# A change to a kernel

A Trainium2 kernel in raw Bass. Each change is traced through the code before it is run; then its result is given, and at the end why.

## The inputs

From the reference program:

~~~python
D_MODEL = 2048
BATCH = 1
SEQ = 256
DEPTH = 1
DEC_BATCH = 8
DEC_SEQ = 1
PAST_LEN = 2048
PAGE_SIZE = 128
N_META = 16
N_HEADS = 8
DK = D_MODEL // 16
DV = D_MODEL // N_HEADS
D_CONV = D_MODEL
CONV_W = 3
D_FF = 11 * D_MODEL // 4
CHUNK = 128
EPS = 1e-6
D_IN_PROJ = 4 * D_CONV + 2 * N_HEADS * DK + 3 * N_HEADS * DV + 2 * N_HEADS
kernel_name = 'hybrid_shortconv_mlstm_decoder_step'
_drawn_inputs = setup_inputs
def setup_inputs(seed: int = 0) -> dict:
    key = jax.random.key(seed)
    ks = jax.random.split(key, 20)
    def nrm(k, shape, scale):
        return jax.random.normal(k, shape, jnp.float32) * scale
    return {
        'x_prompt': nrm(ks[0], (BATCH, SEQ, D_MODEL), 1.0),
        'x_sample': nrm(ks[1], (DEC_BATCH, DEC_SEQ, D_MODEL), 1.0),
        'state_mlstm_C': nrm(ks[2], (DEPTH, DEC_BATCH, N_HEADS, DK, DV), DK ** -0.5),
        'state_mlstm_n': nrm(ks[3], (DEPTH, DEC_BATCH, N_HEADS, DK), DK ** -0.5),
        'state_mlstm_m': nrm(ks[4], (DEPTH, DEC_BATCH, N_HEADS), 1.0),
        'state_shortconv': nrm(ks[5], (DEPTH, DEC_BATCH, CONV_W - 1, D_CONV), 0.5),
        'state_ffnconv': nrm(ks[6], (DEPTH, DEC_BATCH, CONV_W - 1, 2 * D_FF), 0.5),
        'meta_tokens': nrm(ks[7], (N_META, D_MODEL), 1.0),
        'norm1_g': 1.0 + nrm(ks[8], (DEPTH, D_MODEL), 0.02),
        'w_in': nrm(ks[9], (DEPTH, D_MODEL, D_IN_PROJ), D_MODEL ** -0.5),
        'b_if': jnp.concatenate([nrm(ks[10], (DEPTH, N_HEADS), 0.1),
                                 3.0 + nrm(ks[11], (DEPTH, N_HEADS), 0.5)], axis=-1),
        'w_shortconv': nrm(ks[12], (DEPTH, CONV_W, D_CONV), CONV_W ** -0.5),
        'w_out': nrm(ks[13], (DEPTH, D_MODEL, D_MODEL), D_MODEL ** -0.5),
        'norm2_g': 1.0 + nrm(ks[14], (DEPTH, D_MODEL), 0.02),
        'w_up': nrm(ks[15], (DEPTH, D_MODEL, 2 * D_FF), D_MODEL ** -0.5),
        'w_ffconv': nrm(ks[16], (DEPTH, CONV_W, 2 * D_FF), CONV_W ** -0.5),
        'w_down': nrm(ks[17], (DEPTH, D_FF, D_MODEL), D_FF ** -0.5),
        'norm_f_g': 1.0 + nrm(ks[18], (D_MODEL,), 0.02),
    }
def setup_inputs(seed=0):
    import zlib
    import numpy as np
    out = dict(_drawn_inputs(seed))
    spreads = {}
    factors = {'norm2_g': 2.904, 'norm_f_g': 2.826}
    for name, (base, spread) in spreads.items():
        noise = np.random.default_rng([zlib.crc32(name.encode()), seed]).standard_normal(out[name].shape)
        drawn = base * np.exp(spread * noise) if base else spread * noise
        out[name] = __import__('jax').numpy.asarray(drawn.astype(out[name].dtype))
    for name, factor in factors.items():
        out[name] = (out[name] * factor).astype(out[name].dtype)
    return out
~~~

## The kernel

This version passes the check below. Parts that the changes do not touch are left out, as marked.

~~~python
import numpy as np
import concourse.bass as bass
from concourse import mybir
from contextlib import ExitStack
def hybrid_decoder_step(nc, ins, outs, scratch_rows, scratch_v, scratch_q):
    f32, f32r = mybir.dt.float32, mybir.dt.float32r
    ALU, ACT = mybir.AluOpType, mybir.ActivationFunctionType
    (x_prompt, x_sample, state_C, state_n, state_m, state_sconv, state_fconv, meta, norm1_g,
     w_in, b_if, w_sconv, w_out, norm2_g, w_up, w_fconv, w_down, norm_f_g) = ins
    (y_prompt, y_sample, p_C, p_n, p_m, p_sconv, p_fconv,
     s_C, s_n, s_m, s_sconv, s_fconv) = outs
    P = 128
    D = w_in.shape[1]
    NMETA = meta.shape[0]
    SEQ = x_prompt.shape[1]
    NS = x_sample.shape[0]
    H = state_C.shape[2]
    DK, DV = state_C.shape[3], state_C.shape[4]
    DFF = w_down.shape[1]
    EPS = 1e-6
    KSCALE = DK ** -0.5
    KT = D // P
    FT = DFF // P
    TP = NMETA + SEQ
    NT = TP + NS
    CW = w_sconv.shape[1]
    C0 = NMETA - 2 * (CW - 1)
    M0 = NMETA - (CW - 1)
    NCU = NT - C0
    NM = NT - M0
    PM = TP - M0
    NF = NT - NMETA
    MW = (NM + 3) // 4 * 4
    T2 = TP - 2 * P
    TL = NT - 2 * P
    NLAST = CW - 1 + NS
    OU, OC, OB = 0, D, 2 * D
    OQ = 3 * D
    OK = OQ + H * DK
    OV = OK + H * DK
    OO = OV + H * DV
    OIF = OO + H * DV
    OGA = OIF + 2 * H
    OGB = OGA + D
    GS = P // NS
    JG = DK // GS
    QC = DV + 8
    PB = 6 * KT + CW * 2 * FT + 8
    KU = 8
    RING = 4
    HST = 5
    PST = 6
    CH = 2
    FC = FT // CH
    DOWN_UNITS = ((0, 8), (8, 8), (16, FC - 16))
    HEAD_U = 32
    U_B = H * HEAD_U
    U_C = U_B + 2 * KT
    U_CH = 4 * FC + 3 * KT
    S_B = U_B // 2
    S_C = S_B + KT
    S_CH = 2 * FC + KT
    U_END = U_C + CH * U_CH
    R_EM, R_ES, R_DEC, R_W, RW = PM, 2 * PM, 2 * PM + NS, 2 * PM + 2 * NS, 2 * PM + 3 * NS
# ... lines 65 to 67 left out
    WG = W2 + T2
    WN = WG + 3
    Q2P, Q3P, Q4P = 32, 64, 96
    TK = Q3P + T2
    GF = 32
    Q = 32
    NQ = P // Q
    FR = NS * (CW - 1) * 2 * FT
    WR = CW * 2 * FT
    whole = WR // Q * Q
    FB = (2 * FT + Q - 1) // Q
    LAST = 16 * (4 * NQ + 2)
    GR = GF + H
    GL = 2 * GF
    GM = GL + GR
    ctx = ExitStack()
    with ctx:
        def sb(name, shape, dt=f32):
            return ctx.enter_context(nc.sbuf_tensor(name, shape, dt))
        def sem(name):
            return ctx.enter_context(nc.semaphore(name))
        xres = sb("xres", [P, KT, NT])
# ... lines 90 to 94 left out
        ident = sb("ident", [P, P])
        ones = sb("ones", [P, P])
# ... lines 97 to 107 left out
        acc = sb("acc", [P, NM])
# ... lines 109 to 113 left out
        REGION = (nc.sbuf_usable_end - base - 64) // 32 * 32
        sb("region", [P, REGION // 4])
        cursor = [0]
        def at(name, shape, dt=f32):
            size = int(np.prod(shape[1:])) * 4
            size = (size + 31) // 32 * 32
            t = nc.alloc_sbuf_tensor_at(name, shape, dt, offset=base + cursor[0])
            cursor[0] += size
            assert cursor[0] <= REGION, (name, cursor[0])
            return t
        HEAD = (2 * KT * MW * 4 - 2 * KT * NM * 4 + 511) // 512 * 512 + 2 * KT * NM * 4
# ... lines 125 to 223 left out
        sqs = at("sqs", [P, NM])
        cursor_co = cursor[0]
        co = at("co", [P, NLAST, Q])
        cursor[0] = cursor_co + NLAST * FB * Q * 4
        rm2 = at("rm2", [P, NM])
        rt2 = at("rt2", [P, NM])
        zs = at("zs", [P, 2, NM])
        cz = at("cz", [P, 2, NF])
        sg = at("sg", [P, NF])
        gg = at("gg", [P, NF])
        hid = at("hid", [P, NF])
        x3 = at("x3", [P, 2, NF])
        xg3 = at("xg3", [P, 2, 2 * P])
        rfs = at("rfs", [P, 9])
        each = at("each", [NS, P])
        rs = at("rs", [P, 1])
        rf, rfm, rfr = rfs[:, 0:3], rfs[:, 3:6], rfs[:, 6:9]
        cursor[0] += (448 - cursor[0]) % 512
        hh_b = cursor[0]
        fx = at("fx", [P, FR // Q, Q])
        fct = at("fct", [P, NS, CW - 1, 2 * FT])
        tmp_f = at("tmp_f", [P, 2 * FT, NS])
        wfx = at("wfx", [P, WR // Q + 1, Q])
        hh_end = cursor[0]
        cursor[0] = 0
        hl = at("hl", [P, FC, NF], f32r)
        cursor[0] = hh_b
# ... lines 251 to 258 left out
        bank = [ctx.enter_context(nc.psum_tensor(f"strip{i}", [P, 512], f32)) for i in range(RING)]
        aux = [ctx.enter_context(nc.psum_tensor(f"aux{i}", [P, 512], f32)) for i in range(4)]
# ... lines 261 to 296 left out
        h_step, hs_step, n_step = sem("h_step"), sem("hs_step"), sem("n_step")
        dec_done, kv_ready, c_updated, sacc_step = sem("dec_done"), sem("kv_ready"), sem("c_updated"), sem("sacc_step")
        cu_done, conv_step, a_done, ag_done, p_gate, b_done, mixed, mix_split = (
            sem("cu_done"), sem("conv_step"), sem("a_done"), sem("ag_done"), sem("p_gate"),
            sem("b_done"), sem("mixed"), sem("mix_split"))
        sig_a, sig_o, sig_b = sem("sig_a"), sem("sig_o"), sem("sig_b")
        sq_done, acc_done, x2g_step, acc_clear = (
            sem("sq_done"), sem("acc_done"), sem("x2g_step"), sem("acc_clear"))
        last_turned, r2_spread, r2_step, r2_root = (
            sem("last_turned"), sem("r2_spread"), sem("r2_step"), sem("r2_root"))
        fconv_step, sig_f, gg_done, hid_done, hid_split = (
            sem("fconv_step"), sem("sig_f"), sem("gg_done"), sem("hid_done"), sem("hid_split"))
        each_done, s_turned, x3_step, y_turned, y_copied, ssqf_done, rf_step, rf_root, y_done, y1_done = (
            sem("each_done"), sem("s_turned"), sem("x3_step"), sem("y_turned"), sem("y_copied"), sem("ssqf_done"), sem("rf_step"),
            sem("rf_root"), sem("y_done"), sem("y1_done"))
        up_turned, pads_clear = sem("up_turned"), sem("pads_clear")
        last_stored, up_stored, moved, stored = sem("last_stored"), sem("up_stored"), sem("moved"), sem("stored")
        x_bank = (bank[2], bank[3], aux[2], aux[3], aux[0], aux[1])
        block = ctx.enter_context(nc.Block())
        def used(u):
            return u + 1 + RING
        def out_of(s):
            return s + 1 + RING
        def col(c, j):
            return vecs[:, bass.ds(c * KT + j, 1)]
        @block.sync
        def _(sp):
            x_t = [(0, NMETA, P, x_prompt[0, 0:P - NMETA, :]),
                   (1, 0, P, x_prompt[0, P - NMETA:2 * P - NMETA, :]),
                   (2, 0, T2, x_prompt[0, 2 * P - NMETA:SEQ, :])]
            sp.sem_inc(lo_done, RING)
            def load_x(q):
                for j, a, b, src in x_t:
                    c = slice(q * D // 4, (q + 1) * D // 4)
                    sp.dma_start(x_tok[a:b, j, c], src[:, c]).then_inc(x_in[q], 16)
            def load(u, slot, src, kk):
                sp.wait_ge(lo_done, u + 1)
                sp.dma_start(w_raw[:, slot, 0:kk * P].rearrange("p (k n) -> p k n", k=kk),
                             src).then_inc(unit_landed[slot], 16)
# ... lines 336 to 339 left out
            def load_strip(u, i, view, c):
                for h in range(2):
                    load(u + h, (i + h) % RING, view[:, h * KU:(h + 1) * KU, bass.ds(c, P)], KU)
            def front(n):
                for s, c in enumerate((OQ + n * DK, OK + n * DK, OV + n * DV, OV + n * DV + P)):
                    load_strip(n * HEAD_U + 2 * s, 2 * s, w_in_v, c)
            def first_front():
                def first_unit(s, h, c):
                    load(2 * s + h, 2 * s + h, w_in_v[:, h * KU:(h + 1) * KU, c:c + P], KU)
                def third_unit(slot, c, h, done, value):
                    sp.wait_ge(done, value)
                    sp.dma_start(w_raw[:, slot, :].rearrange("p (k n) -> p k n", k=KU),
                                 w_in_v[:, h * KU:(h + 1) * KU, c:c + P]).then_inc(unit_landed[slot], 16)
# ... lines 353 to 378 left out
            def back(n):
                for jj in range(2):
                    for s, o in enumerate((OU, OC, OB, OGA, OO, OGB)):
                        load_strip(n * HEAD_U + 8 + 12 * jj + 2 * s, 2 * s, w_in_v, n * DV + o + jj * P)
# ... lines 383 to 403 left out
            for i, c in enumerate((slice(0, P), slice(P, D // 2), slice(D // 2, D))):
                sp.wait_ge(y_done, i + 1)
                sp.dma_start(y_prompt[0, 0:P, c], yt[:, 0, c]).then_inc(stored, 16)
            sp.wait_ge(y_done, 4)
            sp.dma_start(y_sample[:, 0, :].rearrange("b (m c) -> m b c", c=P), ys[:, :]).then_inc(stored, 16)
        @block.gpsimd
        def _(g):
            g.memset(ident[:, :], 0.0).then_inc(const_done, 1)
            g.memset(ones[:, :], 1.0).then_inc(const_done, 1)
            g.wait_ge(const_done, 2)
            g.affine_select(out=ident[:, :], in_=ident[:, :], compare_op=ALU.not_equal, fill=1.0,
                            base=0, pattern=[[-1, P]], channel_multiplier=1).then_inc(const_done, 1)
            g.memset(acc[:, :], 0.0).then_inc(const_done, 1)
            g.memset(msq[:, :], 1.0).then_inc(msq_clear, 1)
            g.memset(b_row[:, :], 0.0).then_inc(const_done, 1)
# ... lines 419 to 463 left out
            def spread(lo, n):
                return vecs[:, lo:lo + n].unsqueeze(2).broadcast_to([P, n, NS])
# ... lines 466 to 470 left out
            def conv_state():
                g.wait_ge(f_ready, 3)
                fcv = fct[:, :, :, :].rearrange("p b t f -> p t f b")
                g.tensor_tensor(pre_f[:, :, :], fcv[:, 0], spread(6 * KT, 2 * FT), ALU.mult).then_inc(pre_step, 1)
                g.wait_ge(pre_step, 3)
                g.tensor_tensor(tmp_f[:, :, :], fcv[:, 1], spread(6 * KT + 2 * FT, 2 * FT), ALU.mult)\
                 .then_inc(pre_step, 1)
                g.wait_ge(pre_step, 5)
                g.tensor_tensor(pre_f[:, :, :], pre_f[:, :, :], tmp_f[:, :, :], ALU.add).then_inc(pre_step, 1)
            dec = rb[:, R_DEC:R_DEC + NS]
            def back(n, first=False):
                s0 = n * 16
                j0 = n * 2
# ... lines 484 to 489 left out
                g.tensor_tensor(wsc[:, :], rb[:, R_W:R_W + NS], scale_t[:, :], ALU.mult).then_inc(wsc_done, 1)
                g.tensor_tensor(qkd[:, :, 2], dec, ones[:, 0:NS], ALU.mult).then_inc(qkd_done, 1)
                g.wait_ge(evacuated, out_of(s0 + 1))
                g.tensor_tensor(qkd[:, :, 0], q_t[:, PM:NM], ones[:, 0:NS], ALU.mult).then_inc(qkd_done, 1)
                g.wait_ge(wsc_done, n + 1)
                g.tensor_tensor(qkd[:, :, 1], tails[:, T2:T2 + NS], wsc[:, :], ALU.mult).then_inc(qkd_done, 1)
# ... lines 496 to 506 left out
                for jj in range(2):
# ... lines 508 to 513 left out
                    if jj == 0:
                        ps = n * PST
                        g.wait_ge(p_done, n + 1)
                        g.tensor_tensor(wx[:, Q1:PM], pt[:, Q1:PM], pt[:, W1:W2], ALU.add).then_inc(psum_step, 1)
                        g.tensor_tensor(wx[:, 0:Q1], pt[:, 0:Q1], ones[:, 0:Q1], ALU.mult).then_inc(psum_step, 1)
                        g.tensor_tensor(wx[:, PM:NM], q_t[:, PM:NM], sn[:, :], ALU.mult).then_inc(psum_step, 1)
                        g.wait_ge(psum_step, ps + 1)
                        g.tensor_tensor(wx[:, Q2:PM], wx[:, Q2:PM], pt[:, W2:WG], ALU.add).then_inc(psum_step, 1)
                        g.wait_ge(psum_step, ps + 4)
                        g.tensor_tensor(p_hi[:, :], wx[:, 0:NM], ones[:, 0:1].broadcast_to([P, NM]), ALU.mult).then_inc(psum_step, 1)
                        g.wait_ge(psum_step, ps + 5)
                        g.tensor_tensor(p_lo[:, :], wx[:, 0:NM], p_hi[:, :].bitcast(f32), ALU.subtract).then_inc(psum_step, 1)
                        g.wait_ge(vb_in, n * 32 + 32)
                        for jp in range(JG // 2):
# ... lines 528 to 531 left out
                            g.tensor_tensor(kv[:, :, :], vg[:, :].unsqueeze(1).broadcast_to([P, 2, DV]),
                                            kw_p.unsqueeze(2).broadcast_to([P, 2, DV]), ALU.mult).then_inc(kv_ready, 1)
                            g.wait_ge(kv_ready, n * (JG // 2) + (jp + 1))
                            if jp == 0:
# ... lines 536 to 558 left out
            def store_last(q):
                p0 = q * Q
                c = slice(p0, p0 + Q)
                g.dma_start(p_sconv[0, 0].rearrange("t (j q c) -> q j t c", q=NQ, c=Q)[q],
                            co[p0:p0 + KT, 0:CW - 1, :]).then_inc(last_stored, 16)
                g.dma_start(s_sconv[0, :, CW - 2, :].rearrange("b (j q c) -> q j b c", q=NQ, c=Q)[q],
                            co[p0:p0 + KT, CW - 1:, :]).then_inc(last_stored, 16)
                g.dma_start(s_n[0, :, :, c].rearrange("b h c -> h b c"),
                            co[p0 + KT:p0 + KT + H, CW - 1:, :]).then_inc(last_stored, 16)
                g.dma_start(p_n[0, 0, :, c], co[p0 + KT:p0 + KT + H, 0, :]).then_inc(last_stored, 16)
# ... lines 569 to 571 left out
            for m in range(KT):
                g.wait_ge(sq_done, m + 2)
                g.wait_ge(acc_done, m + 1)
                g.tensor_tensor(acc[:, :], acc[:, :], sqs[:, :], ALU.add).then_inc(acc_done, 1)
                if m == 0:
                    g.wait_ge(mix_split, 2 * KT)
# ... lines 578 to 582 left out
                    g.dma_start(wfx[p, WR // Q, :], wf_r[WR - Q:WR, p]).then_inc(fconv_in, 16)
                if m == 9:
                    conv_state()
                if m == 10:
                    g.wait_ge(last_turned, 1)
                    mr = slice(KT + H, KT + H + 1)
                    g.dma_start(s_m[0], co[mr, CW - 1:, 0:H]).then_inc(last_stored, 16)
                    g.dma_start(p_m[0], co[mr, 0, 0:H]).then_inc(last_stored, 16)
                if m in range(11, 11 + NQ):
                    store_last(m - 11)
            g.wait_ge(r2_spread, 1)
            g.memset(acc[:, :], 0.0).then_inc(acc_clear, 1)
            g.memset(rfm[:, :], 1.0).then_inc(acc_clear, 1)
            g.tensor_tensor(each[:, :].rearrange("p (m b) -> p m b", b=NS), ident[0:NS, 0:NS].unsqueeze(1).broadcast_to([NS, KT, NS]),
                            ones[0:NS, :].rearrange("p (m b) -> p m b", b=NS), ALU.mult).then_inc(each_done, 1)
            with g.Fori(0, FT) as f:
                g.wait_ge(sig_f, f + 1)
                g.tensor_tensor(gg[:, :], sg[:, :], cz[:, 0, :], ALU.mult).then_inc(gg_done, 1)
                g.wait_ge(fconv_step, f * 10 + 10)
                g.wait_ge(gg_done, f + 1)
                g.tensor_tensor(hid[:, :], gg[:, :], cz[:, 1, :], ALU.mult).then_inc(hid_done, 1)
            def store_up(q, e):
                p0 = q * Q
                w = min(Q, 2 * FT - e * Q)
                f = slice(e * Q, e * Q + w)
                g.dma_start(p_fconv[0, 0].rearrange("t (f q c) -> q f t c", q=NQ, c=Q)[q, f],
                            uo[p0:p0 + w, 0:CW - 1, e, :]).then_inc(up_stored, 16)
                g.dma_start(s_fconv[0, :, CW - 2, :].rearrange("b (f q c) -> q f b c", q=NQ, c=Q)[q, f],
                            uo[p0:p0 + w, CW - 1:, e, :]).then_inc(up_stored, 16)
            g.wait_ge(acc_clear, 1)
            for m in range(KT, 2 * KT - 1):
                g.wait_ge(sq_done, m + 2)
                g.wait_ge(acc_done, m + 1)
                g.tensor_tensor(acc[:, 0:NF], acc[:, 0:NF], sqs[:, 0:NF], ALU.add).then_inc(acc_done, 1)
                if m == KT:
                    g.wait_ge(up_turned, 1)
# ... lines 619 to 621 left out
        def _(act):
            def split_hi(u, slot, n16):
                act.wait_ge(unit_landed[slot], n16)
                act.wait_ge(unit_used, u + 1)
                act.activation(w_hi[:, slot, :], w_raw[:, slot, :], ACT.Copy).then_inc(hi_done, 1)
            def step(n, per, base_u, i):
                u4 = n * per + (base_u + i + RING)
                split_hi(u4, i % RING, n * (16 * per // RING) + 16 * ((base_u + i) // RING + 2))
            act.dma_start(var_rows[0:KT, :], norm1_g[0].rearrange("(j p) -> j p", p=P)).then_inc(norm_in, 16)
            act.dma_start(x_tok[0:NMETA, 0, :], meta).then_inc(ends_in, 16)
            act.dma_start(x_tok[T2:TL, 2, :], x_sample[:, 0, :]).then_inc(ends_in, 16)
            act.wait_ge(norm_turned, 1)
            act.activation(vecs[:, 0:KT], aux[0][:, 0:KT], ACT.Copy).then_inc(copied, 1)
            act.wait_ge(copied, 1)
            for k in range(KT):
# ... lines 637 to 643 left out
                for kept in (k - 2, k) if k % 4 == 3 else ():
                    act.wait_ge(xl_done, kept + 1)
                    act.activation(xres[:, kept, :], x_bank[kept % 6][:, 0:NT], ACT.Copy).then_inc(x_copied, 1)
                if k == 7:
                    act.wait_ge(hi_done, 2)
                    split_hi(1, 1, 16)
            act.wait_ge(hi_done, 4)
            def squares(j):
                r = P if j < 2 else TL
                if j > 0:
                    act.wait_ge(ssq_done, j)
                act.activation(sq_junk[0:r, :], x_tok[0:r, j, :], ACT.Square, accum_out=ssq[0:r, j:j + 1])\
                 .then_inc(ssq_done, 1)
            act.wait_ge(const_done, 5)
            act.activation(scale_t[:, :], ones[:, 0:NS], ACT.Copy, scale=KSCALE).then_inc(scale_done, 1)
            act.wait_ge(ends_in, 16 * 2)
            for q in range(4):
# ... lines 661 to 664 left out
            s_C_v = s_C[0].rearrange("b h (g j) v -> h g b (j v)", j=JG)
            def front(n, first=False):
                for i in range(8):
                    step(n, HEAD_U, 0, i)
                    if first and i == 0:
                        act.wait_ge(ms_done, 2)
                        act.activation(rms[:, :], msq[:, :], ACT.Sqrt).then_inc(rms_done, 1)
                    if first and i == 2:
                        act.wait_ge(params_turned, 1)
# ... lines 674 to 699 left out
            def store_v(n):
                act.wait_ge(vs_done, n * 2 + 1)
                act.dma_start(scratch_v[bass.ds(n, 1), :].rearrange("a (b v) -> (a b) v", b=NS), v24[T2:T2 + NS, :])\
                   .then_inc(vs_stored, 16)
            def store_q(n):
                act.wait_ge(vs_done, n * 2 + 2)
                act.dma_start(scratch_q_w[n], qkd24[:, :].rearrange("r (g j) -> r g j", j=JG))\
                   .then_inc(vs_stored, 16)
            def sample_values():
                act.activation(v24[:, 0:P], aux[3][Q2P:Q2P + T2 + NS, 0:P], ACT.Copy)
                act.activation(v24[:, P:DV], aux[3][Q3P:Q3P + T2 + NS, 0:P], ACT.Copy).then_inc(vs_done, 1)
            def token_values():
                act.activation(v_hi[:, 0:2, 0:DV], aux[1][:, :].rearrange("p (j v) -> p j v", j=2), ACT.Copy)
                act.activation(v_1[:, :], aux[1][:, DV:2 * DV], ACT.Copy).then_inc(v_kept, 1)
            def last_values():
                for w, q0 in enumerate((Q2P, Q3P)):
                    for p0 in (Q2P, Q3P):
                        act.activation(v_hi[p0:p0 + T2, 2, w * P:(w + 1) * P], aux[3][q0:q0 + T2, 0:P], ACT.Copy)
            def back(n, first=False, last=False):
                j0 = n * 2
                s0 = n * 16
# ... lines 721 to 798 left out
            back(H - 1, last=True)
            def square_into(m, src):
                act.wait_ge(acc_done, m + 1)
                act.activation(sqs[:, 0:src.shape[1]], src, ACT.Square).then_inc(sq_done, 1)
            act.sem_inc(sq_done, 1)
            with act.Fori(0, KT // 4) as n:
# ... lines 805 to 809 left out
            act.wait_ge(r2_step, 1)
            act.activation(rt2[:, :], rm2[:, :], ACT.Sqrt).then_inc(r2_root, 1)
            for c in range(CH):
                u0 = U_C + c * U_CH
                with act.Fori(0, FC // 2) as n:
                    for p in range(2):
                        step(n, 8, u0, 4 * p)
                        step(n, 8, u0, 4 * p + 1)
                        step(n, 8, u0, 4 * p + 2)
                        act.wait_ge(fconv_step, n * 20 + (10 * c * FC + 10 * p + 5))
                        act.activation(sg[:, :], cz[:, 0, :], ACT.Sigmoid).then_inc(sig_f, 1)
                        step(n, 8, u0, 4 * p + 3)
                u1 = u0 + 4 * FC
                if c == 0:
                    with act.Fori(0, KT // 4) as n:
                        for i in range(12):
                            step(n, 12, u1, i)
            for m in range(KT):
                for i in range(3):
                    if u1 + 3 * m + i + RING < U_END:
                        step(0, 12, u1, 3 * m + i)
                act.wait_ge(x3_step, 2 * m + 1)
                square_into(KT + m, x3[:, m % 2, :])
                if m % 4 == 0 and m > 0:
                    gq = m // 4 - 1
                    act.wait_ge(y_turned, 4 * (gq + 1))
                    for t in range(2):
                        act.activation(yt[:, t, 512 * gq:512 * gq + 512], aux[t][:, :], ACT.Copy)\
                         .then_inc(y_copied, 1)
            act.wait_ge(rf_step, 3)
            act.activation(rfr[:, :], rfm[:, :], ACT.Sqrt).then_inc(rf_root, 1)
            act.wait_ge(rf_step, 7)
            act.wait_ge(y_copied, 2 * (KT // 4 - 1))
            act.activation(yt[:, 1, 0:D // 2], yt[:, 1, 0:D // 2], ACT.Copy, scale=rf[:, 1:2]).then_inc(y1_done, 1)
            act.wait_ge(y1_done, 1)
            act.dma_start(y_prompt[0, P:2 * P, 0:D // 2], yt[:, 1, 0:D // 2]).then_inc(stored, 16)
            act.activation(yt[:, 1, D // 2:D * 3 // 4], yt[:, 1, D // 2:D * 3 // 4], ACT.Copy, scale=rf[:, 1:2])
            act.wait_ge(y_turned, KT)
            act.activation(yt[:, 1, D * 3 // 4:D], aux[1][:, :], ACT.Copy, scale=rf[:, 1:2]).then_inc(y1_done, 1)
            act.wait_ge(y1_done, 2)
            act.dma_start(y_prompt[0, P:2 * P, D // 2:D], yt[:, 1, D // 2:D]).then_inc(stored, 16)
            act.wait_ge(pc_stored, 16 * H)
            act.wait_ge(c_stored, 16 * H)
            act.wait_ge(moved, 16 * 2)
# ... lines 854 to 857 left out
        def _(v):
            def split_lo(u, slot):
                v.wait_ge(hi_done, u + 1)
                v.tensor_tensor(w_lo[:, slot, :], w_raw[:, slot, :], w_hi[:, slot, :].bitcast(f32),
                                ALU.subtract).then_inc(lo_done, 1)
            def step(n, per, base_u, i):
                split_lo(n * per + (base_u + i + RING), i % RING)
            def take(u, b, out, c0, width, from_c=C0):
                v.wait_ge(unit_used, used(u))
                v.tensor_tensor(out, bank[b][:, c0 - from_c:c0 - from_c + width], rbc[:, c0:c0 + width], ALU.mult).then_inc(evacuated, 1)
            def take_kv(u, b, out, tail):
                v.wait_ge(unit_used, used(u))
                v.tensor_tensor(out, bank[b][:, 0:2 * P], rbc[:, 0:2 * P], ALU.mult)
                v.tensor_tensor(tails[:, tail:tail + NT - 2 * P], bank[b][:, 2 * P:NT], rbc[:, 2 * P:NT], ALU.mult)\
                 .then_inc(evacuated, 1)
            def refine(r, c, root, mean, out, done, d0):
                v.reciprocal(out[0:r, c], root[0:r, c]).then_inc(done, 1)
                v.wait_ge(done, d0 + 1)
                v.tensor_tensor(root[0:r, c], out[0:r, c], out[0:r, c], ALU.mult).then_inc(done, 1)
                v.wait_ge(done, d0 + 2)
                v.scalar_tensor_tensor(out=root[0:r, c], in0=root[0:r, c], scalar=-0.5, in1=mean[0:r, c],
                                       op0=ALU.mult, op1=ALU.mult).then_inc(done, 1)
                v.wait_ge(done, d0 + 3)
                v.scalar_tensor_tensor(out=out[0:r, c], in0=root[0:r, c], scalar=1.5, in1=out[0:r, c],
                                       op0=ALU.add, op1=ALU.mult).then_inc(done, 1)
            v.sem_inc(evacuated, RING)
            v.wait_ge(pads_clear, 3)
            v.wait_ge(const_done, 3)
            v.tensor_reduce(sel[:, :], ident[:, :].rearrange("p (g b) -> p b g", b=NS), mybir.AxisListType.X, ALU.add)\
             .then_inc(sel_done, 1)
            for k in range(KT):
# ... lines 889 to 892 left out
                if k % 2 == 1:
                    v.tensor_copy(xres[:, k - 1, :], x_bank[(k - 1) % 6][:, 0:NT]).then_inc(x_kept, 1)
                if k == 3:
                    v.wait_ge(half_hi, 1)
# ... lines 897 to 899 left out
                if k in (3, 11):
# ... lines 901 to 904 left out
                    v.tensor_scalar(w_hi[:, u, :], w_raw[:, u, :], 1.0, None, ALU.mult).then_inc(hi_done, 1)
            v.wait_ge(lo_done, RING + 4)
            v.wait_ge(ssq_done, 3)
            v.wait_ge(msq_clear, 1)
            v.tensor_scalar(msq[:, 0:2], ssq[:, 0:2], 1.0 / D, EPS, ALU.mult, ALU.add).then_inc(ms_done, 1)
            v.tensor_scalar(msq[0:TL, 2:3], ssq[0:TL, 2:3], 1.0 / D, EPS, ALU.mult, ALU.add).then_inc(ms_done, 1)
            def norm_rows():
                v.wait_ge(rms_done, 1)
                refine(P, slice(0, 3), rms, msq, rtok, rtok_done, 0)
                v.wait_ge(rtok_done, 4)
                for j in range(3):
                    r = P if j < 2 else TL
                    v.tensor_scalar(diag[0:r, j, :], ident[0:r, :], rtok[0:r, j:j + 1], None, ALU.mult)\
                     .then_inc(diag_done, 1)
            def front(n, first=False):
                u0 = n * HEAD_U
                s0 = n * 16
# ... lines 922 to 1107 left out
            def tile_of(t, m, a, b):
                return t[:, bass.ds(m, 1), a:b].rearrange("p a t -> p (a t)")
# ... lines 1110 to 1116 left out
            def out_four(n):
                for q in range(4):
                    m = n * 4 + q
                    step(n, 8, U_B, 2 * q)
                    v.wait_ge(unit_used, used(n * 8 + (U_B + 2 * q + 1)))
                    v.wait_ge(sq_done, m + 1)
                    v.wait_ge(x2g_step, m * 2 + 1)
                    v.tensor_tensor(x2s[:, :], bank[q][:, 0:NM], tile_of(xres, m, M0, NT), ALU.add)\
# ... lines 1125 to 1145 left out
            v.wait_ge(r2_spread, 1)
            v.tensor_scalar(rm2[:, :], aux[0][:, 0:NM], 1.0 / D, EPS, ALU.mult, ALU.add).then_inc(r2_step, 1)
            v.wait_ge(r2_root, 1)
            refine(P, slice(0, NM), rt2, rm2, rbc, r2_step, 1)
            v.wait_ge(r2_step, 5)
            for c in range(CH):
                u0 = U_C + c * U_CH
                s0 = S_C + c * S_CH
                with v.Fori(0, FC // 2) as n:
                    for p in range(2):
# ... lines 1156 to 1182 left out
                        fl = n * 2 + p
                        v.tensor_scalar(tile_of(hh, fl, 0, NF), hid[:, :], 1.0, None, ALU.mult).then_inc(hid_split, 1)
                        v.wait_ge(hid_split, f * 2 + 1)
                        v.tensor_tensor(tile_of(hl, fl, 0, NF), hid[:, :], tile_of(hh, fl, 0, NF).bitcast(f32),
# ... lines 1187 to 1199 left out
            v.wait_ge(evacuated, out_of(s1 - 1))
            v.wait_ge(last_stored, LAST)
            v.wait_ge(fconv_step, 10 * FT)
            v.transpose(uo[:, :, :, :].rearrange("p t e c -> p (t e c)"), up_last[:, :, :].rearrange("p t f -> p (t f)"))\
             .then_inc(up_turned, 1)
            for m in range(KT):
                for i in range(3):
                    if u1 + 3 * m + i + RING < U_END:
                        step(0, 12, u1, 3 * m + i)
                v.wait_ge(unit_used, used(u1 + 3 * m + 2))
                if m >= 2:
                    v.wait_ge(sq_done, KT + m)
                v.tensor_tensor(x3[:, m % 2, :], bank[m % RING][:, 0:NF], xres[:, m, NMETA:NT], ALU.add)\
                 .then_inc(x3_step, 1)
                v.wait_ge(x3_step, 2 * m + 1)
                if m >= 2:
                    v.wait_ge(y_turned, m - 1)
                g_m = vecs[:, 2 * KT + m:2 * KT + m + 1]
                v.tensor_scalar(xs[:, m, :], x3[:, m % 2, 2 * P:NF], g_m, None, ALU.mult)
                v.tensor_scalar(xg3[:, m % 2, :], x3[:, m % 2, 0:2 * P], g_m, None, ALU.mult).then_inc(x3_step, 1)
            v.wait_ge(ssqf_done, 1)
            v.wait_ge(acc_clear, 2)
            for j, b in enumerate((aux[3], bank[0], bank[1])):
                r = P if j < 2 else NS
                v.tensor_scalar(rfm[0:r, j:j + 1], b[0:r, 0:1], 1.0 / D, EPS, ALU.mult, ALU.add).then_inc(rf_step, 1)
            v.wait_ge(rf_root, 1)
            refine(P, slice(0, 3), rfr, rfm, rf, rf_step, 3)
            v.wait_ge(rf_step, 7)
            v.wait_ge(y_copied, 2 * (KT // 4 - 1))
            q = D // 4
            for c in (slice(0, P), slice(P, D // 2)):
                v.tensor_scalar(yt[:, 0, c], yt[:, 0, c], rf[:, 0:1], None, ALU.mult).then_inc(y_done, 1)
            v.tensor_scalar(yt[:, 0, D // 2:3 * q], yt[:, 0, D // 2:3 * q], rf[:, 0:1], None, ALU.mult)
            v.wait_ge(y_turned, KT)
            v.tensor_scalar(yt[:, 0, 3 * q:D], aux[0][:, :], rf[:, 0:1], None, ALU.mult).then_inc(y_done, 1)
            v.wait_ge(s_turned, 2)
            v.tensor_copy(rs[:, :], aux[3][:, 1:2]).then_inc(rf_step, 1)
            v.wait_ge(rf_step, 8)
            v.tensor_scalar(ys[:, :], aux[2][:, 0:P], rs[:, :], None, ALU.mult).then_inc(y_done, 1)
        @block.tensor
        def _(pe):
            def turn(out, in_, k):
                return pe.transpose(out, in_, ident[0:k, 0:k])
            pe.sem_inc(unit_used, RING)
            pe.wait_ge(const_done, 3)
            pe.wait_ge(const_done, 4)
            def warm(count):
                for _ in range(count):
                    pe.matmul(aux[1][:, 0:NM], ones[:, :], acc[:, :], start=True, stop=True)
            warm(5)
# ... lines 1250 to 1259 left out
                def part(k, j):
                    n = P if j < 2 else TL
                    return turn(x_bank[k % 6][:, j * P:j * P + n], x_tok[0:n, j, k * P:(k + 1) * P], n)
# ... lines 1263 to 1276 left out
            def first_hi(s, lo, hi):
# ... lines 1278 to 1288 left out
                return mm
            def first_lo_part(s, lo, hi, last=False):
                c0 = C0 if s == 0 else 0
                h = lo // KU
                if h == 0:
                    pe.wait_ge(first_lo, s + 1)
                else:
                    pe.wait_ge(lo_done, RING + 2 * (s + 1))
                for k in range(lo, hi):
                    pe.wait_ge(xh_done, k + 1)
                    mm = pe.matmul(bank[s][:, 0:NT - c0], w_lo[:, 2 * s + h, (k - h * KU) * P:(k - h * KU + 1) * P],
                                   xh[:, k, c0:NT], start=False, stop=(last and k == KT - 1))
                return mm
            def gates(lo, hi):
                for k in range(lo, hi):
                    for t, xt in enumerate((xh, xl)):
                        mm = pe.matmul(aux[1][0:GM, 0:NT], gws[:, k, :], xt[:, k, :], start=(k == 0 and t == 0),
                                       stop=(k == KT - 1 and t == 1))
                return mm
# ... lines 1308 to 1324 left out
            first_hi(0, 12, 16)
            first_lo_part(0, 12, 16, True).then_inc(unit_used, 2)
            first_hi(1, 12, 16)
            first_lo_part(1, 8, 16, True).then_inc(unit_used, 1)
            pe.wait_ge(x_kept, KT // 2)
            pe.wait_ge(x_copied, KT // 2)
# ... lines 1331 to 1340 left out
            turn(aux[2][:, 2 * P:2 * P + NS * H], n_rows[:, :], NS * H).then_inc(f_turned, 1)
            def unit(u, slot, b, k0, kk, rh, rl, c0, c1, first, last, waits=(), frees=1):
                pe.wait_ge(hi_done, u + 1)
                for k in range(kk):
# ... lines 1345 to 1348 left out
                    for t, xt in enumerate((rh, rl)):
                        pe.matmul(bank[b][:, 0:c1 - c0], w_hi[:, slot, w], xt[:, k0 + k, c0:c1],
                                  start=(first and k == 0 and t == 0), stop=False)
                pe.wait_ge(lo_done, u + 1 + RING)
                for k in range(kk):
                    w = slice(k * P, (k + 1) * P)
                    mm = pe.matmul(bank[b][:, 0:c1 - c0], w_lo[:, slot, w], rh[:, k0 + k, c0:c1],
                                   start=False, stop=(last and k == kk - 1))
                if frees:
                    mm.then_inc(unit_used, frees)
            def strip(s, u, i, b, rh, rl, c0, c1, need=(), between=None):
                for h in range(2):
                    if h == 1 and between is not None:
                        between()
                    waits = [(k - h * KU, sm, x) for k, sm, x in need if k // KU == h]
                    if h == 1:
                        waits.append((2, evacuated, s + 2))
                    unit(u + h, (i + h) % RING, b, h * KU, KU, rh, rl, c0, c1, h == 0, h == 1, waits)
            def tiles_ready(done, per, start, n):
                return [(0, done, start + per * (n // 2)), (n // 2, done, start + per * (n - 2)),
                        (n - 2, done, start + per * (n - 1)), (n - 1, done, start + per * n)]
            def mix_strip(n, s, c0, c1, between=None):
                strip(n * 16 + s, n * HEAD_U + 2 * s, 2 * s, s % RING, xh, xl, c0, c1, (), between)
            def spread_r():
                pe.wait_ge(diag_done, 3)
                for j in range(3):
                    r = P if j < 2 else TL
                    mm = pe.matmul(aux[3][:, j * P:j * P + r], ones[0:r, :], diag[0:r, j, 0:r], start=True, stop=True)
                mm.then_inc(r_spread, 1)
            def front(n, first=False):
                for s in range(4):
                    if first and s < 2:
                        continue
                    mix_strip(n, s, C0 if s == 0 else 0, NT, spread_r if first and s == 2 else None)
                    if first and s == 3:
                        pe.wait_ge(r_done, 1)
                        pe.wait_ge(s_step, 3)
                        for j in range(3):
                            r = P if j < 2 else T2
                            mm = turn(aux[1][0:r, j * H:(j + 1) * H], a_row[:, j * P:j * P + r], H)
                        mm.then_inc(a_turned, 1)
            def back(n):
                for s in range(4, 16):
                    mix_strip(n, s, C0, NT)
                    if s == 4:
                        pe.wait_ge(evacuated, out_of(n * 16 + 3))
                        for c0, k0, nr, q0, nq in ((0, 0, P, 0, PM), (W1, P, P, Q1, PM - Q1), (W2, 2 * P, T2, Q2, T2)):
                            keys = k_t[:, k0:k0 + nr] if k0 < 2 * P else tails[:, 0:T2]
                            mm = pe.matmul(aux[0][0:nr, c0:c0 + nq], keys, q_t[:, q0:q0 + nq],
                                           start=True, stop=True)
                        mm.then_inc(scores_done, 1)
                        for t in range(2):
                            for w in range(2):
# ... lines 1402 to 1412 left out
                    if s == 10:
# ... lines 1414 to 1429 left out
                        mm = pe.matmul(state, k_hi[0:TK, 2, :], v_hi[0:TK, 2, :], start=False, stop=True)
                        mm.then_inc(cn_done, 1)
                        pe.wait_ge(sel_done, 1)
                        pe.wait_ge(sacc_step, (n + 1) * (JG + 1))
                        for w in range(2):
                            mm = pe.matmul(aux[0][:, PM + w * NS:PM + (w + 1) * NS], sacc[:, 0, w * P:(w + 1) * P],
                                           sel[:, :], start=True, stop=True)
                        mm.then_inc(sample_done, 1)
                        pe.wait_ge(psum_step, n * PST + PST)
                        pe.matmul(aux[2][:, 0:NM], ones[:, :].bitcast(f32r), p_hi[:, :], start=True, stop=False)
# ... lines 1440 to 1448 left out
            def out_strip(i, q, need=()):
                strip(i * 4 + (S_B + q), i * 8 + (U_B + 2 * q), 2 * q, q, mh, ml, 0, NM, need)
            def out_unit(q, h, waits, frees):
                unit(U_B + 2 * q + h, 2 * q + h, q, h * KU, KU, mh, ml, 0, NM, h == 0, h == 1, waits, frees)
# ... lines 1453 to 1461 left out
            def up_strip(c, i, q, need=(), between=None):
                strip(i * 4 + (S_C + c * S_CH + q), i * 8 + (U_C + c * U_CH + 2 * q), 2 * q, q, xh, xl, 0, NM, need, between)
            def down_strip(c, i, q, need=(), bank_free=None):
                u = i * 12 + (U_C + c * U_CH + 4 * FC + 3 * q)
                for h, (k, kk) in enumerate(DOWN_UNITS):
                    waits = [(x - k, sm, value) for x, sm, value in need if k <= x < k + kk]
                    if h == 2 and bank_free is not None:
                        waits.append((2,) + bank_free)
                    unit(u + h, (3 * q + h) % RING, q, k, kk, hh, hl, 0, NF, h == 0, h == len(DOWN_UNITS) - 1, waits)
            for c in range(CH):
                if c == 0:
                    def spread_r2():
                        pe.wait_ge(acc_done, KT + 1)
                        pe.matmul(aux[0][:, 0:NM], ones[:, :], acc[:, :], start=True, stop=True).then_inc(r2_spread, 1)
                    up_strip(0, 0, 0, tiles_ready(x2g_step, 2, 1, KT), spread_r2)
                    for q in range(1, 4):
# ... lines 1478 to 1489 left out
            def turn_y(m):
                pe.wait_ge(x3_step, 2 * m + 2)
                if m % 4 == 0:
                    pe.wait_ge(y_copied, 2 * (m // 4))
                o = (m % 4) * P
                turn(aux[0][:, o:o + P], xg3[:, m % 2, 0:P], P)
                turn(aux[1][:, o:o + P], xg3[:, m % 2, P:2 * P], P).then_inc(y_turned, 1)
            for m in range(KT):
                free = (evacuated, s1 + m + 2) if m < RING - 1 else (x3_step, 2 * (m + 1 - RING) + 1)
                down_strip(1, m // 4, m % 4, hid_need if m == 0 else (), free)
                if m > 0:
                    turn_y(m - 1)
            def sums(squares, first, last):
                for j, b in enumerate((aux[3], bank[0], bank[1])):
                    r = P if j < 2 else NS
                    mm = pe.matmul(b[0:r, 0:1], squares[:, j * P:j * P + r], ones[:, 0:1], start=first, stop=last)
                return mm
            pe.wait_ge(acc_done, 2 * KT)
            sums(acc, True, False)
            pe.wait_ge(sq_done, 2 * KT + 1)
            sums(sqs, False, True).then_inc(ssqf_done, 1)
            turn_y(KT - 1)
            turn(aux[2][:, 0:P], xs[:, :, :].rearrange("p m b -> p (m b)"), P).then_inc(s_turned, 1)
            pe.wait_ge(each_done, 1)
            pe.wait_ge(rf_step, 7)
            pe.matmul(aux[3][:, 1:2], each[:, :], rf[0:NS, 2:3], start=True, stop=True).then_inc(s_turned, 1)
_INS = ['x_prompt', 'x_sample', 'state_mlstm_C', 'state_mlstm_n', 'state_mlstm_m', 'state_shortconv',
        'state_ffnconv', 'meta_tokens', 'norm1_g', 'w_in', 'b_if', 'w_shortconv', 'w_out', 'norm2_g',
        'w_up', 'w_ffconv', 'w_down', 'norm_f_g']
def out_shapes(a):
    depth, nb, heads, dk, dv = a['state_mlstm_C'].shape
    b, seq, d = a['x_prompt'].shape
    rows, ff2 = a['state_ffnconv'].shape[2:]
    return [(b, seq, d), a['x_sample'].shape, (depth, b, heads, dk, dv), (depth, b, heads, dk), (depth, b, heads),
            (depth, b, rows, d), (depth, b, rows, ff2), (depth, nb, heads, dk, dv), (depth, nb, heads, dk),
            (depth, nb, heads), (depth, nb, rows, d), (depth, nb, rows, ff2)]
def kernel(**inputs):
    import concourse.bacc as _bacc
# ... lines 1528 to 1532 left out
    ins = [nc.dram_tensor(f"in_{n}", arrays[n].shape, f32, kind="ExternalInput").ap() for n in _INS]
    outs = [nc.dram_tensor(f"out_{i}", s, f32, kind="ExternalOutput").ap() for i, s in enumerate(out_shapes(arrays))]
    nb, heads, _, dv = arrays['state_mlstm_C'].shape[1:]
    seq_w = arrays['x_prompt'].shape[1] + arrays['w_shortconv'].shape[1] - 1
    rows = nc.dram_tensor("scratch_rows", (heads, 2 * seq_w + 3 * nb), f32, kind="Internal").ap()
    vrows = nc.dram_tensor("scratch_v", (heads, nb * dv), f32, kind="Internal").ap()
    qrows = nc.dram_tensor("scratch_q", (heads, nb * 3 * arrays['state_mlstm_C'].shape[3]), f32, kind="Internal").ap()
# ... lines 1540 to 1543 left out
~~~

## The check

Each version is built for the chip and then run in the instruction-level simulator with its race detector on. The run must end, and the outputs must be finite and agree with the reference within bounds. A version can fail by a data race, a semaphore race, a deadlock, NaN or inf, wrong values, a read of memory that it has not written, or a refusal by the build. The simulator fills memory that was never written with NaN and refuses most reads of bytes that still belong to an earlier tile.

## Change 1, to the kernel above

~~~diff
--- before.py
+++ after.py
@@ -235,7 +235,8 @@
         x3 = at("x3", [P, 2, NF])
         xg3 = at("xg3", [P, 2, 2 * P])
         rfs = at("rfs", [P, 9])
-        each = at("each", [NS, P])
+        eps = at("eps", [P, 1])
+        each = at("each", [P, P])
         rs = at("rs", [P, 1])
         rf, rfm, rfr = rfs[:, 0:3], rfs[:, 3:6], rfs[:, 6:9]
         cursor[0] += (448 - cursor[0]) % 512
@@ -306,11 +307,13 @@
             sem("last_turned"), sem("r2_spread"), sem("r2_step"), sem("r2_root"))
         fconv_step, sig_f, gg_done, hid_done, hid_split = (
             sem("fconv_step"), sem("sig_f"), sem("gg_done"), sem("hid_done"), sem("hid_split"))
-        each_done, s_turned, x3_step, y_turned, y_copied, ssqf_done, rf_step, rf_root, y_done, y1_done = (
+        each_done, s_turned, x3_step, y_turned, y_copied, ssqf_done, rf_step, y_done, y1_done = (
             sem("each_done"), sem("s_turned"), sem("x3_step"), sem("y_turned"), sem("y_copied"), sem("ssqf_done"), sem("rf_step"),
-            sem("rf_root"), sem("y_done"), sem("y1_done"))
+            sem("y_done"), sem("y1_done"))
         up_turned, pads_clear = sem("up_turned"), sem("pads_clear")
         last_stored, up_stored, moved, stored = sem("last_stored"), sem("up_stored"), sem("moved"), sem("stored")
+        rf_root = sem("rf_root")
+        x3_half, sq_half = sem("x3_half"), sem("sq_half")
         x_bank = (bank[2], bank[3], aux[2], aux[3], aux[0], aux[1])
         block = ctx.enter_context(nc.Block())
         def used(u):
@@ -592,9 +595,9 @@
                     store_last(m - 11)
             g.wait_ge(r2_spread, 1)
             g.memset(acc[:, :], 0.0).then_inc(acc_clear, 1)
-            g.memset(rfm[:, :], 1.0).then_inc(acc_clear, 1)
-            g.tensor_tensor(each[:, :].rearrange("p (m b) -> p m b", b=NS), ident[0:NS, 0:NS].unsqueeze(1).broadcast_to([NS, KT, NS]),
-                            ones[0:NS, :].rearrange("p (m b) -> p m b", b=NS), ALU.mult).then_inc(each_done, 1)
+            g.memset(eps[:, :], EPS).then_inc(acc_clear, 1)
+            g.tensor_tensor(each[:, :].rearrange("p (m b) -> p m b", b=NS), ident[:, P - NS:P].unsqueeze(1).broadcast_to([P, KT, NS]),
+                            ones[:, :].rearrange("p (m b) -> p m b", b=NS), ALU.mult).then_inc(each_done, 1)
             with g.Fori(0, FT) as f:
                 g.wait_ge(sig_f, f + 1)
                 g.tensor_tensor(gg[:, :], sg[:, :], cz[:, 0, :], ALU.mult).then_inc(gg_done, 1)
@@ -824,21 +827,31 @@
                     with act.Fori(0, KT // 4) as n:
                         for i in range(12):
                             step(n, 12, u1, i)
+            act.wait_ge(acc_clear, 2)
+            act.activation(rfr[:, 0:1], eps[:, :], ACT.Sqrt).then_inc(rf_root, 1)
             for m in range(KT):
                 for i in range(3):
                     if u1 + 3 * m + i + RING < U_END:
                         step(0, 12, u1, 3 * m + i)
-                act.wait_ge(x3_step, 2 * m + 1)
-                square_into(KT + m, x3[:, m % 2, :])
+                if m == KT - 1:
+                    act.wait_ge(rf_root, 1)
+                    act.wait_ge(acc_done, 2 * KT)
+                    act.wait_ge(x3_half, 1)
+                    act.activation(sqs[:, 0:P], x3[:, m % 2, 0:P], ACT.Square).then_inc(sq_half, 1)
+                    act.wait_ge(x3_step, 2 * m + 1)
+                    act.activation(sqs[:, P:NF], x3[:, m % 2, P:NF], ACT.Square).then_inc(sq_done, 1)
+                else:
+                    act.wait_ge(x3_step, 2 * m + 1)
+                    square_into(KT + m, x3[:, m % 2, :])
                 if m % 4 == 0 and m > 0:
                     gq = m // 4 - 1
                     act.wait_ge(y_turned, 4 * (gq + 1))
                     for t in range(2):
                         act.activation(yt[:, t, 512 * gq:512 * gq + 512], aux[t][:, :], ACT.Copy)\
                          .then_inc(y_copied, 1)
-            act.wait_ge(rf_step, 3)
-            act.activation(rfr[:, :], rfm[:, :], ACT.Sqrt).then_inc(rf_root, 1)
-            act.wait_ge(rf_step, 7)
+            act.wait_ge(ssqf_done, 1)
+            act.activation(rfr[:, :], aux[3][:, 0:3], ACT.Sqrt, bias=eps[:, :], scale=1.0 / D).then_inc(rf_root, 1)
+            act.wait_ge(rf_step, 5)
             act.wait_ge(y_copied, 2 * (KT // 4 - 1))
             act.activation(yt[:, 1, 0:D // 2], yt[:, 1, 0:D // 2], ACT.Copy, scale=rf[:, 1:2]).then_inc(y1_done, 1)
             act.wait_ge(y1_done, 1)
@@ -872,6 +885,8 @@
                  .then_inc(evacuated, 1)
             def refine(r, c, root, mean, out, done, d0):
                 v.reciprocal(out[0:r, c], root[0:r, c]).then_inc(done, 1)
+                newton(r, c, root, mean, out, done, d0)
+            def newton(r, c, root, mean, out, done, d0):
                 v.wait_ge(done, d0 + 1)
                 v.tensor_tensor(root[0:r, c], out[0:r, c], out[0:r, c], ALU.mult).then_inc(done, 1)
                 v.wait_ge(done, d0 + 2)
@@ -1209,8 +1224,15 @@
                 v.wait_ge(unit_used, used(u1 + 3 * m + 2))
                 if m >= 2:
                     v.wait_ge(sq_done, KT + m)
-                v.tensor_tensor(x3[:, m % 2, :], bank[m % RING][:, 0:NF], xres[:, m, NMETA:NT], ALU.add)\
-                 .then_inc(x3_step, 1)
+                if m == KT - 1:
+                    v.tensor_tensor(x3[:, m % 2, 0:P], bank[m % RING][:, 0:P], xres[:, m, NMETA:NMETA + P], ALU.add)\
+                     .then_inc(x3_half, 1)
+                    v.wait_ge(x3_half, 1)
+                    v.tensor_tensor(x3[:, m % 2, P:NF], bank[m % RING][:, P:NF], xres[:, m, NMETA + P:NT], ALU.add)\
+                     .then_inc(x3_step, 1)
+                else:
+                    v.tensor_tensor(x3[:, m % 2, :], bank[m % RING][:, 0:NF], xres[:, m, NMETA:NT], ALU.add)\
+                     .then_inc(x3_step, 1)
                 v.wait_ge(x3_step, 2 * m + 1)
                 if m >= 2:
                     v.wait_ge(y_turned, m - 1)
@@ -1218,13 +1240,11 @@
                 v.tensor_scalar(xs[:, m, :], x3[:, m % 2, 2 * P:NF], g_m, None, ALU.mult)
                 v.tensor_scalar(xg3[:, m % 2, :], x3[:, m % 2, 0:2 * P], g_m, None, ALU.mult).then_inc(x3_step, 1)
             v.wait_ge(ssqf_done, 1)
-            v.wait_ge(acc_clear, 2)
-            for j, b in enumerate((aux[3], bank[0], bank[1])):
-                r = P if j < 2 else NS
-                v.tensor_scalar(rfm[0:r, j:j + 1], b[0:r, 0:1], 1.0 / D, EPS, ALU.mult, ALU.add).then_inc(rf_step, 1)
-            v.wait_ge(rf_root, 1)
-            refine(P, slice(0, 3), rfr, rfm, rf, rf_step, 3)
-            v.wait_ge(rf_step, 7)
+            v.tensor_scalar(rfm[:, :], aux[3][:, 0:3], 1.0 / D, EPS, ALU.mult, ALU.add).then_inc(rf_step, 1)
+            v.wait_ge(rf_step, 1)
+            v.wait_ge(rf_root, 2)
+            refine(P, slice(0, 3), rfr, rfm, rf, rf_step, 1)
+            v.wait_ge(rf_step, 5)
             v.wait_ge(y_copied, 2 * (KT // 4 - 1))
             q = D // 4
             for c in (slice(0, P), slice(P, D // 2)):
@@ -1233,8 +1253,8 @@
             v.wait_ge(y_turned, KT)
             v.tensor_scalar(yt[:, 0, 3 * q:D], aux[0][:, :], rf[:, 0:1], None, ALU.mult).then_inc(y_done, 1)
             v.wait_ge(s_turned, 2)
-            v.tensor_copy(rs[:, :], aux[3][:, 1:2]).then_inc(rf_step, 1)
-            v.wait_ge(rf_step, 8)
+            v.tensor_copy(rs[:, :], aux[3][:, 4:5]).then_inc(rf_step, 1)
+            v.wait_ge(rf_step, 6)
             v.tensor_scalar(ys[:, :], aux[2][:, 0:P], rs[:, :], None, ALU.mult).then_inc(y_done, 1)
         @block.tensor
         def _(pe):
@@ -1499,20 +1519,23 @@
                 down_strip(1, m // 4, m % 4, hid_need if m == 0 else (), free)
                 if m > 0:
                     turn_y(m - 1)
-            def sums(squares, first, last):
-                for j, b in enumerate((aux[3], bank[0], bank[1])):
-                    r = P if j < 2 else NS
-                    mm = pe.matmul(b[0:r, 0:1], squares[:, j * P:j * P + r], ones[:, 0:1], start=first, stop=last)
-                return mm
+            def sums(squares, j, first, last):
+                t0 = j * P if j < 2 else NF - P
+                return pe.matmul(aux[3][:, j:j + 1], squares[:, t0:t0 + P], ones[:, 0:1], start=first, stop=last,
+                                 skip_group_check=True)
             pe.wait_ge(acc_done, 2 * KT)
-            sums(acc, True, False)
+            for j in range(3):
+                sums(acc, j, j == 0, False)
+            pe.wait_ge(sq_half, 1)
+            sums(sqs, 0, False, False)
             pe.wait_ge(sq_done, 2 * KT + 1)
-            sums(sqs, False, True).then_inc(ssqf_done, 1)
+            sums(sqs, 1, False, False)
+            sums(sqs, 2, False, True).then_inc(ssqf_done, 1)
             turn_y(KT - 1)
             turn(aux[2][:, 0:P], xs[:, :, :].rearrange("p m b -> p (m b)"), P).then_inc(s_turned, 1)
             pe.wait_ge(each_done, 1)
-            pe.wait_ge(rf_step, 7)
-            pe.matmul(aux[3][:, 1:2], each[:, :], rf[0:NS, 2:3], start=True, stop=True).then_inc(s_turned, 1)
+            pe.wait_ge(rf_step, 5)
+            pe.matmul(aux[3][:, 4:5], each[:, :], rf[:, 2:3], start=True, stop=True).then_inc(s_turned, 1)
 _INS = ['x_prompt', 'x_sample', 'state_mlstm_C', 'state_mlstm_n', 'state_mlstm_m', 'state_shortconv',
         'state_ffnconv', 'meta_tokens', 'norm1_g', 'w_in', 'b_if', 'w_shortconv', 'w_out', 'norm2_g',
         'w_up', 'w_ffconv', 'w_down', 'norm_f_g']
~~~

### Trace

1. The hunks, in the diff's order.
 - Region layout: `eps` [P,1] is added and `each` grows from [NS,P] to [P,P].
 - Semaphores: `rf_root` is redeclared further down; `x3_half` and `sq_half` are new.
 - GpSimd: `rfm` memset becomes `eps` memset; `each` is built from `ident[:, P - NS:P]` on 128 partitions.
 - ACT: an early Sqrt of `eps` into `rfr[:, 0:1]`; the last square is split in two; the final Sqrt reads `aux[3][:, 0:3]` with scale and bias.
 - DVE: `newton` is split out of `refine`; the x3 add at m = 15 is split; one `rfm` op reads `aux[3][:, 0:3]`; `rf_step` counts shrink.
 - PE: `sums` writes three columns of `aux[3]`; the spread matmul goes to column 4.

2. Constants: NT = 280, NF = 264, KT = 16, P = 128, NS = 8. Does the larger `each` need more space? `at` takes `shape[1:]`, so 512 bytes either way. `eps` adds 32 bytes, and `cursor[0] += (448 - cursor[0]) % 512` turns that into a growth of 0 or 512 at `hh_b`. The region total cannot be formed from the printed lines; the growth is small.

3. Who writes `eps` before its first read? `g.memset(eps[:, :], EPS).then_inc(acc_clear, 1)` is the second `acc_clear` increment, and ACT has `act.wait_ge(acc_clear, 2)` before the early Sqrt. GpSimd issues both memsets before its `Fori`, after `r2_spread`, which ACT does not hold back. The write of `each` on partitions 8 to 127 is new; earlier owners of those region bytes lie partly in left-out lines. The removed `rfm` memset wrote all partitions after the same wait, but that does not settle the bytes of `each`; no printed line shows a conflict.

4. Does `each` select the right rows? `ident[p, 120 + b]` is 1 only for p = 120 + b, so `each[p, m*8+b]` selects `rf[120+b, 2]`. In `sums`, j = 2 takes `t0 = NF - P` = 136, so partition p holds token 136 + p. Samples are tokens 256 to 263, hence p = 120 to 127. The indices agree. The other rows of `rf[:, 2:3]` are finite statistics of tokens 136 to 255, so zero times them is zero.

5. Is the memset of `rfm` still needed? The single op `v.tensor_scalar(rfm[:, :], aux[3][:, 0:3], ...)` writes 128 rows of three columns, and each column was written by a matmul with 128 output partitions. All of `rfm` is therefore written by that op before `refine` reads it.

6. PSUM bits: `sums(acc, 0, True, False)` has start set; the Trainium skill's PSUM page says this clears the bits of the whole 2 KiB bank on the quadrants written, here all four. Columns 1 and 2 with start False then overwrite, setting bits. The `sqs` matmuls then add in columns 0, 1 and 2. No further start falls between them, so the sums are acc plus sqs, as before. `skip_group_check=True` is a flag about open groups; nothing printed contradicts it.

7. Split at m = 15. DVE waits `sq_done` 31: the seed 1 plus 30 squares, so x3 buffer 1 of m = 13 has been squared. It writes columns 0 to 127 and gives `x3_half` 1; the second write brings `x3_step` from 30 to 31. ACT waits `acc_done` 32, so the add of m = 30 has finished reading `sqs`, then `x3_half`, squares 0:128, gives `sq_half`, waits `x3_step` 31 and squares 128:264. `sq_done` ends at 33 = 2*KT + 1, PE's wait. PE reads `sqs[:, 0:128]` while ACT writes 128:264, disjoint bytes; columns 1 and 2 of the sums wait for 33. The later `xg3` read spans both halves, and DVE has waited `x3_half` and `x3_step` 31. No race there.

8. `rf_step` counts: rfm op 1; `refine(..., rf_step, 1)` gives reciprocal 2, square 3, two scalar ops 4 and 5. The waits in `newton` are 2, 3, 4. ACT, PE and DVE wait 5; the copy into `rs` gives 6 and DVE waits 6. `newton` is defined before any call of `refine` runs. `rf_root` is 1 from the early Sqrt, waited by ACT at m = 15, and 2 from the last Sqrt, which DVE awaits. Does anything cycle? PE gives `ssqf_done` without needing `rf_root`; `turn_y(15)` needs `x3_step` 32, which DVE gives before its `ssqf_done` wait. No deadlock.

9. Column 4: PE's `start=True` write to `aux[3][:, 4:5]` waits `rf_step` 5, which follows DVE's read of columns 0:3 and, through `rf_root` 2, ACT's read. Clearing bits leaves data alone. DVE reads column 4 after `s_turned` 2. Ordered.

10. What orders the two first readers of `aux[3]`? ACT: `act.wait_ge(ssqf_done, 1)` then `act.activation(rfr[:, :], aux[3][:, 0:3], ACT.Sqrt, ...)`. DVE: `v.wait_ge(ssqf_done, 1)` then `v.tensor_scalar(rfm[:, :], aux[3][:, 0:3], ...)`. The following `v.wait_ge(rf_root, 2)` comes after DVE's read, and ACT's `rf_step` wait comes after ACT's read. Nothing lies between the common release and either access, so both are let go by the same increment and read the same bank, all four quadrants, at once. Before the change only DVE read these sums; ACT read `rfm` in SBUF after `rf_step` 3.

11. Is a read against a read harmless? As a byte race, yes: neither writes. As a bank access, no: the Trainium skill's PSUM page puts ScalarE-read with VectorE-read on one bank and quadrant among the pairings that raise `PSUM_COLLISION`, and says the hardware does not arbitrate. Columns 0:3 share bank and quadrants by construction. Whether the simulator's detector reports two reads is not settled by any printed line.

12. Operand legality: the ACT source in PSUM, the [P,1] bias in SBUF and the immediate scale are legal; DVE takes one PSUM input; GpSimd touches only SBUF. The remaining DVE read of `aux[0]` and ACT read of `aux[1]` are in different banks.

13. Weighing: counts, indices, accumulation bits and halves all agree. The one unguarded pair is the simultaneous ACT and DVE read of `aux[3]` after `ssqf_done`, a bank conflict on essentially every schedule by the chip's rule. The forecast is that conflict, with a pass close behind should two reads not be reported.

Verdict before the run: it fails with a data race (chance of passing: 46 in 100).

### Result

The version failed with a data race.

~~~text
PsumBankConflict: PSUM bank conflict (core 0): Activation READ(aux3) and the earlier DVE READ(aux3) both use PSUM bank 7, partitions 0-31, and nothing orders them: the earlier instruction is DVE instruction #1891 and engine Activation is only synchronized with DVE instructions through #1888.
Prior Instruction I-4605 : DVE TensorScalarPtr wait:S[ssqf_done]>=1 out=[dt.float32@rfs_138_set+3:[[9, 128], [1, 3]]] in=[dt.float32@aux3_set:[[512, 128], [1, 3]], 0.00048828125, 0.000001] op0=AluOpType.mult reverse0=False op1=AluOpType.add reverse1=False apply_transpose=False is_tensor_scalar_addr=False is_scalar_tensor_tensor=False is_tensor_tensor_scan=False negate_second_output=False  update:S[rf_step]++1
Current Instruction I-2615 : ACT Activation wait:S[ssqf_done]>=1 out=[dt.float32@rfs_138_set+6:[[9, 128], [1, 3]]] in=[dt.float32@aux3_set:[[512, 128], [1, 3]], dt.float32@eps_139_set:[[1, 128], [1, 1]], 0.00048828125, 0] func=ActivationFunctionType.Sqrt  update:S[rf_root]++1
~~~

## Trying a fix

Step 10 found this fault: the DVE TensorScalarPtr is #1891 (`rfm`), the Activation is the `rfr` Sqrt, and both wait only `ssqf_done` 1 before reading aux3, PSUM bank 7. ACT is synchronized through #1888; it must wait `rf_step` 1, which #1891 itself gives.

~~~diff
--- before.py
+++ after.py
@@ -851,4 +851,5 @@
                          .then_inc(y_copied, 1)
             act.wait_ge(ssqf_done, 1)
+            act.wait_ge(rf_step, 1)
             act.activation(rfr[:, :], aux[3][:, 0:3], ACT.Sqrt, bias=eps[:, :], scale=1.0 / D).then_inc(rf_root, 1)
             act.wait_ge(rf_step, 5)
~~~

The first `rf_step` increment comes on completion of DVE's read, so ACT's read follows it. DVE needs `rf_root` 2 only afterwards, so no cycle forms, and later increments follow the counted one. No total changes. PE's column 4 write still follows both reads through `rf_step` 5. What remains is a fault that the early stop hid, such as the new `each` rows; a pass is likely. Chance of passing: 88 in 100.

The patched version passed the check.

The run confirms that the added wait clears the reported conflict and that no later fault appears; the patched version was not run on a chip. The patch cures the fault and gives up the overlap of the two reads. ACT's `ssqf_done` wait is now redundant. The cause's "must wait `rf_step` 1" is too strong: DVE could instead wait `rf_root` 2 before its read, with ACT reading first.

## Why change 1 failed

In the kernel before the change ACT waited for `rf_step` 3 and read `rfm`, which lies in SBUF, so only DVE read the sums in PSUM.

The deciding rule, two engines in one bank and quadrant, reads included, comes from the Trainium skill's PSUM page. By that page a chip is harmed where the two reads overlap: it raises `PSUM_COLLISION` and colliding readers mostly get wrong data. Whether reads of three columns would overlap was not tried on a chip.

The trace in hindsight. The forecast was right. Step 10 decided it by setting the two waits on `ssqf_done` side by side, and step 11 supplied the rule that makes two reads a conflict; both hold. In step 8 "PE gives `ssqf_done` without needing `rf_root`" holds for PE's own waits alone: PE waits for `sq_half`, which ACT gives only after its wait for `rf_root` 1. No cycle forms, because ACT's earlier Sqrt gives that count. The result settles the doubt in step 11, "not settled by any printed line": the checker does report two reads. Steps 2 and 3 left the region total and earlier owners of `each` open because of left-out lines; the patched version keeps `each` at `[P, P]` and `eps` at `[P, 1]`, and the check refuses neither.

To carry over. Where nothing orders an instruction of one engine against an instruction of another, as when one semaphore value starts both, check whether both touch the same PSUM bank and quadrant, even if both only read.
